# A change to a kernel

A Trainium2 kernel in Tile. Each change is traced through the code before it is run; then its result is given, and at the end why.

## The inputs

From the reference program:

~~~python
D_MODEL = 1024
BATCH = 1
SEQ = 256
DEPTH = 2
GRID_W = 64
CTX_LEN = 256
D_MIX = D_MODEL
NA_HEADS = 8
NA_HEAD_DIM = 64
NA_WIDTH = NA_HEADS * NA_HEAD_DIM
NA_KR = 8
NA_KC = 16
DN_HEAD_DIM = 128
DN_WIDTH = D_MIX - NA_WIDTH
DN_HEADS = DN_WIDTH // DN_HEAD_DIM
DN_CONV = 5
DN_CHUNK = 64
ROPE_THETA = 10000.0
D_FF_DENSE = 2816
N_EXPERTS = 8
TOP_K = 2
D_FF_EXPERT = 3584
N_DENSE = (DEPTH + 1) // 2
N_MOE = DEPTH // 2
DEEPNORM_ALPHA = (2.0 * DEPTH) ** 0.25
DEEPNORM_BETA = (8.0 * DEPTH) ** -0.25
P_IN = 3 * NA_WIDTH + 4 * DN_WIDTH + 4 * DN_HEADS
LN_EPS = 1e-5
RMS_EPS = 1e-6
kernel_name = 'hybrid_natten_gdn_moe_diffusion_block'
_drawn_inputs = setup_inputs
def setup_inputs(seed: int = 0) -> dict:
    key = jax.random.key(seed)
    ks = jax.random.split(key, 32)
    f32 = jnp.float32
    D = D_MODEL
    def nrm(k, shape, s):
        return jax.random.normal(k, shape, f32) * s
    dt = jnp.exp(jax.random.uniform(ks[9], (DEPTH, 2, DN_HEADS), f32, math.log(1e-3), math.log(1e-1)))
    return {
        'x': nrm(ks[0], (BATCH, SEQ, D), 1.0),
        'c': nrm(ks[1], (BATCH, D), 1.0),
        'ctx': nrm(ks[2], (BATCH, CTX_LEN, D), 1.0),
        'c_ctx': nrm(ks[3], (D,), 1.0),
        'w_mod': nrm(ks[4], (DEPTH, D, 6 * D), 0.5 * D ** -0.5),
        'b_mod': nrm(ks[5], (DEPTH, 6 * D), 0.02),
        'w_in': nrm(ks[6], (DEPTH, D, P_IN), D ** -0.5),
        'dn_conv_w': nrm(ks[7], (DEPTH, DN_CONV, 3 * DN_WIDTH), DN_CONV ** -0.5),
        'dn_a_log': jnp.log(jax.random.uniform(ks[8], (DEPTH, 2, DN_HEADS), f32, 1.0, 16.0)),
        'dn_dt_bias': dt + jnp.log(-jnp.expm1(-dt)),
        'dn_norm_g': 1.0 + nrm(ks[10], (DEPTH, DN_HEAD_DIM), 0.02),
        'na_rpb': nrm(ks[11], (DEPTH, NA_HEADS, 2 * NA_KR - 1, 2 * NA_KC - 1), 0.1),
        'na_out_g': 1.0 + nrm(ks[12], (DEPTH, NA_WIDTH), 0.02),
        'w_out': nrm(ks[13], (DEPTH, D_MIX, D), DEEPNORM_BETA * D_MIX ** -0.5),
        'ln1_g': 1.0 + nrm(ks[14], (DEPTH, D), 0.02),
        'ln1_b': nrm(ks[15], (DEPTH, D), 0.02),
        'ln2_g': 1.0 + nrm(ks[16], (DEPTH, D), 0.02),
        'ln2_b': nrm(ks[17], (DEPTH, D), 0.02),
        'ffn_w_gate': nrm(ks[18], (N_DENSE, D, D_FF_DENSE), D ** -0.5),
        'ffn_w_up': nrm(ks[19], (N_DENSE, D, D_FF_DENSE), D ** -0.5),
        'ffn_w_down': nrm(ks[20], (N_DENSE, D_FF_DENSE, D), DEEPNORM_BETA * D_FF_DENSE ** -0.5),
        'moe_router': nrm(ks[21], (N_MOE, D, N_EXPERTS), D ** -0.5),
        'moe_w_gate': nrm(ks[22], (N_MOE, N_EXPERTS, D, D_FF_EXPERT), D ** -0.5),
        'moe_w_up': nrm(ks[23], (N_MOE, N_EXPERTS, D, D_FF_EXPERT), D ** -0.5),
        'moe_w_down': nrm(ks[24], (N_MOE, N_EXPERTS, D_FF_EXPERT, D), DEEPNORM_BETA * D_FF_EXPERT ** -0.5),
    }
def setup_inputs(seed=0):
    import zlib
    import numpy as np
    out = dict(_drawn_inputs(seed))
    spreads = {}
    factors = {'b_mod': 3.564, 'dn_a_log': 4.161, 'dn_norm_g': 44.786, 'na_rpb': 8.0, 'na_out_g': 26.511}
    for name, (base, spread) in spreads.items():
        noise = np.random.default_rng([zlib.crc32(name.encode()), seed]).standard_normal(out[name].shape)
        drawn = base * np.exp(spread * noise) if base else spread * noise
        out[name] = __import__('jax').numpy.asarray(drawn.astype(out[name].dtype))
    for name, factor in factors.items():
        out[name] = (out[name] * factor).astype(out[name].dtype)
    return out
~~~

## The kernel

This version passes the check below. Parts that the changes do not touch are left out, as marked.

~~~python
import math
from contextlib import ExitStack
import numpy as np
import concourse.bass as bass
import concourse.tile as tile
from concourse import bacc, mybir
F32 = mybir.dt.float32
F32R = mybir.dt.float32r
I32 = mybir.dt.int32
AF = mybir.ActivationFunctionType
ALU = mybir.AluOpType
AX = mybir.AxisListType
PSUM = bass.MemoryType.PSUM
DRAM = bass.MemoryType.DRAM
P = 128
D = 1024
KD = D // P
FF = 2816
NFF = FF // P
FE = 3584
NE = 8
ALPHA = 4.0 ** 0.25
LN_EPS = 1e-5
RMS_EPS = 1e-6
NEG = -1e30
def run(*gens):
    gens = list(gens)
    while gens:
        gens = [g for g in gens if next(g, gens) is None]
TURNS = ((0, 0, 7), (3, 0, 7), (1, 0, 4), (4, 0, 7), (1, 4, 7), (5, 0, 7), (2, 0, 4), (6, 0, 7), (2, 4, 7), (7, 0, 7))
ALL = tuple(getattr(mybir.EngineType, n) for n in ("PE", "DVE", "Activation", "Pool", "SP"))
# ... lines 32 to 44 stand in the diff
        ]
    def pool(self, stack, name, bufs=1, side=None, space=None):
        kw = dict(name=name, bufs=bufs, reuse_waits="tile")
        if side:
            kw["side"] = side
        if space is not None:
            kw = dict(name=name, bufs=bufs, space=space)
        return stack.enter_context(self.tc.tile_pool(**kw))
    def mm(self, *a, **k):
        self.nc.tensor.matmul(*a, **k)
    def mm3(self, ps, ah, al, bh, bl, start, stop):
        self.mm(ps, ah, bl, start=start, stop=False)
        self.mm(ps, ah, bh, start=False, stop=False)
        self.mm(ps, al, bh, start=False, stop=stop)
    def split(self, hi, lo, src, eng=None, both=False):
        eng.tensor_copy(hi, src) if both else self.nc.scalar.copy(hi, src)
        (eng or self.nc.vector).tensor_tensor(lo, src, hi.bitcast(F32), ALU.subtract)
    def load(self, src):
        if self.early:
            return self.early.pop(0)
        self.nload += 1
        t = self.slots[self.nload % len(self.slots)] if self.slots else self.raw.tile([P, 2048], F32, name="raw", tag="raw")
        self.nc.sync.dma_start(t[:, 0 : src.shape[-1]], src)
        return t
    def wsplit(self, r, w=2048, eng=(None, None), both=False):
        for j in range((w + 1023) // 1024):
            n = min(1024, w - 1024 * j)
            self.nws += 1
            t = self.wslots[self.nws % 4] if self.wslots else self.wsp.tile([P, 2, 1024], F32R, name="ws", tag="ws")
            self.split(t[:, 0, 0:n], t[:, 1, 0:n], r[:, j * 1024 : j * 1024 + n], eng[j], both)
            yield t[:, 0], t[:, 1]
    def big(self, shape=(P, 512), dt=F32, name="big"):
        return self.pb.tile(list(shape), dt, name=name, tag="b")
    def s2(self, shape, dt=F32, name="s2"):
        return self.pt.tile(list(shape), dt, name=name, tag="t")
    def inp(self, shape, name):
        return self.big(shape, name=name)
    def tmp(self, name):
        return self.pd.tile([P, 4, P], F32, name=name, tag="d")
# ... lines 84 to 89 stand in the diff
        kw = dict(bufs=dict(m=1, g=3).get(tag, 2))
        return self.ps.tile(list(shape), F32, name=name, tag=tag, **kw)
    def run(self):
        nc, tc, I = self.nc, self.tc, self.I
        with ExitStack() as top:
            self.const = c = self.pool(top, "const")
            self.dram = top.enter_context(tc.tile_pool(name="scr", bufs=1, space=DRAM))
            self.cst = c.tile([P, 5, P], F32, name="cst")
            self.st = self.pool(top, "st", bufs=4)
# ... lines 99 to 102 left out
            early = self.pool(pre, "early")
# ... lines 104 to 119 left out
            self.mhalf = c.tile([P, 16], F32, name="mhalf")
# ... lines 121 to 128 left out
            self.x1_d = self.dram.tile([4, P, D], F32, name="x1d")
            self.x2_d = self.dram.tile([4, P, D], F32, name="x2d")
            self.mod_queue = [(0, n) for n in range(4, 12)] + [(1, n) for n in range(12)]
            with pre:
# ... lines 133 to 138 left out
                X = self.xtiles()
                xt = [[self.big(name="xt") for _ in range(2)] for i in range(4)]
                nc.gpsimd.dma_start(self.rope, I["rope"])
                steps = [self.xpose_mod(*self.mod_cols(0, 0, w), w, xt[2 * w : 2 * w + 2], X) for w in range(2)]
# ... lines 143 to 160 left out
        for half in range(2):
# ... lines 162 to 182 left out
        sm = self.s2([P, 4, 2], name="msum")
# ... lines 184 to 223 left out
    def mixer(self, l, X, tail, keep=None):
        nc, tc, I = self.nc, self.tc, self.I
        last = l == 1
        NT = 2 if last else 4
        with ExitStack() as mx:
# ... lines 229 to 379 left out
            NP = [four(4, f"NP{d}") for d in range(2)]
# ... lines 381 to 450 left out
            def stream():
                kas = (s for p in (8, 9) for s in fill_pair(p))
                qas = (s for p in (6, 7) for s in fill_pair(p))
                vas = [fill_tok(0, ch, 4) for ch in range(2)]
                if last:
                    yield from one(kas)
                    yield from one(kas)
                    yield from zipped(heads(2), [one(kas), one(kas)] + vas)
                    yield from zipped(heads(0), [one(qas) for _ in range(4)])
                    done["q"] = True
                    yield from attention()
                    yield from z()
                else:
                    yield from one(kas)
                    yield from one(kas)
                    yield from zipped(heads(2), [one(kas), one(kas), fill_tok(1, 0, NT), fill_tok(1, 1, NT)])
                    yield from zipped(heads(0), vas)
                    done["q"] = True
                    yield from qas
                    yield from attention()
# ... lines 471 to 568 left out
                x1 = self.pool(keep, "x1", side="right").tile([P, 2, D], F32, name="x1")
# ... lines 570 to 574 left out
            S, V = {}, {}
# ... lines 576 to 629 left out
        V[d, i] = [None, S0]
# ... lines 631 to 650 left out
        V[d, i][0] = vn
# ... lines 652 to 751 left out
                st = self.st.tile([P, 4], F32, name="st", tag="st")
# ... lines 753 to 826 left out
        yield from self.merged(4, [flat(t) for t in o], gain, ms)
    def row(self, l, c, w, alloc):
        ts = []
        for hf in range(2):
            ps = self.pst("tp", name="rowps")
            for j in range(4):
                col = self.mods[l][:, c + 4 * hf + j, w : w + 1].broadcast_to([P, P])
                self.mm(ps[:, j * P : (j + 1) * P], col, self.ident, start=True, stop=True)
            t = alloc(hf)
            self.nc.scalar.copy(t, ps)
            ts.append(t)
        return ts
    def merge_out(self, l, w, ms, xs, gr, tags=("acc", "g")):
        st = [self.st.tile([P, 2, 6], F32, name="bst", tag="bst") for i in range(2)]
        tok = lambda i, k: [t[:, i * P : (i + 1) * P] for t in ms[k]]
        for hf in range(2):
# ... lines 843 to 859 left out
        st = [self.st.tile([P, 2, 6], F32, name="bst", tag="bst") for i in range(2)]
        tok = lambda i, k: [t[:, i * P : (i + 1) * P] for t in ms[k]]
        ws = [[], []]
# ... lines 863 to 871 left out
        for hf in range(2):
# ... lines 873 to 880 left out
    def residual(self, x, y, g, alpha, st=None):
# ... lines 882 to 887 left out
    def rows(self, src, tl, alloc=None):
# ... lines 889 to 896 left out
        mv = self.st.tile([P, 2], F32, name="mv", tag="mv")
# ... lines 898 to 903 left out
        mv = self.row_stats(st)
# ... lines 905 to 909 left out
        gb = []
# ... lines 911 to 919 left out
        ts = xs[0:2]
# ... lines 921 to 926 left out
        gb = self.ln_rows(l, which)
# ... lines 928 to 934 left out
    def ffn(self, X, tail):
        nc, I = self.nc, self.I
        m = self.mods[0]
        for half in range(2):
            H = []
            for f in range(11):
# ... lines 941 to 944 left out
                    H.append([tile(f"H{b}") for b in "hl"])
# ... lines 946 to 953 left out
                if half == 0 and f == 0:
                    hls = list(hls)
# ... lines 956 to 965 left out
                sg = self.s2([P, 512], name="sg")
# ... lines 967 to 975 left out
            for w in (None,) if half == 0 else (1, 0):
                tl = range(4) if w is None else (2 * w, 2 * w + 1)
                if w is not None:
                    st = [self.st.tile([P, 2, 6], F32, name="bst", tag="bst") for i in range(2)]
                    steps = self.norm_mod(0, 1, w, [xs[i] for i in tl] + [st], 1, 0, X2, self.x2_d if w == 0 else None)
# ... lines 981 to 997 left out
                if w == 1:
                    self.mod_next(12)
                    run(steps)
        return X2, steps
    def moe(self, x1, ab):
        nc, tc, I = self.nc, self.tc, self.I
        v = nc.vector
        with ExitStack() as st:
            F = self.pool(st, "e")
            F2 = self.pool(st, "e2", bufs=2)
            raw2 = [self.pool(st, f"raw{j}") for j in range(3, NS)]
# ... lines 1009 to 1015 stand in the diff
            nc.sync.dma_start(iota, I["iota"])
            r = [p.tile([P, 2048], F32, name="raw", tag="raw") for p in [self.raw] * 3 + raw2]
            self.slots = [r[3], r[-1], r[-2], r[1], r[2], r[0], *r[-3:3:-1]]
            self.wslots = [p.tile([P, 2, 1024], F32R, name="ws", tag="ws") for p in [self.wsp] * 2 + [wsp2] * 2]
            self.nload, self.nws = 0, 0
            early = self.load_ahead(0)
            gb = [[F2.tile([P, 512], F32, name="gb", tag=t) for hf in range(2)] for t in ("hh", "hl")]
            for j, hf in np.ndindex(2, 2):
                nc.sync.dma_start(gb[j][hf], I["ln"][j, 1:2, 512 * hf : 512 * hf + 512].broadcast_to([P, 512]))
            hT = F.tile([P, KD, 256], F32, name="hT", tag="x")
# ... lines 1026 to 1032 stand in the diff
            lg = F.tile([P, 2, NE], F32, name="lg")
            for i in range(2):
                with tc.high_priority(offset=0 if i else tc.cur_priority - self.mark):
                    tok = slice(i * P, (i + 1) * P)
                    for hf in range(2):
                        pt = self.pst("tp", (P, 4, P), name="xps")
                        for c in range(4):
                            nc.tensor.transpose(pt[:, c], x1[:, i, 512 * hf + c * P : 512 * hf + (c + 1) * P], self.ident)
                        for c in range(4):
# ... lines 1042 to 1062 left out
            V = F.tile([P, 8, NE], F32, name="V")
            pos, sel, gate = (V[:, 2 * j : 2 * j + 2] for j in (1, 2, 3))
            sm = F.tile([P, 2, 4], F32, name="sm")
            v.tensor_tensor(t3, lj, le, ALU.is_equal)
            v.tensor_tensor(t3, t3, before.unsqueeze(1).broadcast_to([P, 2, NE, NE]), ALU.mult)
            v.tensor_tensor(t4, lj, le, ALU.is_gt)
            v.tensor_add(t3, t3, t4)
            v.tensor_reduce(gate, t3, AX.X, ALU.add)
            v.tensor_scalar(sel, gate, 1.5, None, ALU.is_lt)
            pp = self.pst("e", (P, 3, NE), name="pp")
            self.mm(pp[:, 2], self.ones, sel[:, 0], start=True, stop=False)
            self.mm(pp[:, 2], self.ones, sel[:, 1], start=False, stop=True)
# ... lines 1075 to 1089 stand in the diff
            def places(e, oh, part=0):
                for i in range(2):
                    pe, se = pos[part][:, i, e : e + 1], sel[:, i, e : e + 1]
                    v.tensor_scalar(oh[:, i], iota[:, 0:P], pe, se, ALU.is_equal, ALU.mult)
            def pick(e, part=0, oh=None):
                if oh is None:
                    oh = F2.tile([P, 2, P], F32, name="oh", tag="oh", bufs=1)
                    places(e, oh, part)
                for q in range(4):
                    gp = self.pst("e", (P, 2, P), name="gp")
                    for c in range(2):
                        k = 2 * q + c
                        for i in range(2):
                            self.mm(gp[:, c], ht[:, i, k * P : (k + 1) * P], oh[:, i], start=i == 0, stop=i == 1)
# ... lines 1104 to 1112 stand in the diff
                    ye[j] = yh, yl
                for i in range(2):
# ... lines 1115 to 1129 stand in the diff
            for t in self.wslots:
                nc.gpsimd.tensor_copy(t[:, 0, 0:1], gate[:, 1, 0:1])
            split = [list(self.wsplit(r, eng=[None, nc.gpsimd])) for r in early[0:2]]
            v.tensor_tensor(gate, gate, sel, ALU.mult)
            v.tensor_reduce(sm[:, :, 1:2], gate, AX.X, ALU.add)
            v.reciprocal(sm[:, :, 2:3], sm[:, :, 1:2])
            v.tensor_tensor(gate, gate, sm[:, :, 2:3].broadcast_to([P, 2, NE]), ALU.mult)
            key = F.tile([P, NE], F32, name="key")
            rank = F.tile([P, NE], F32, name="rank")
            turn = F.tile([P, NE, NE], F32, name="turn")
# ... lines 1140 to 1153 left out
            full = [P, 8, NE, NE]
            v.tensor_tensor(t6, V.unsqueeze(2).broadcast_to(full), turn.unsqueeze(1).broadcast_to(full), ALU.mult)
            v.tensor_reduce(ordered, t6, AX.X, ALU.add)
            later = F.tile([P, 2, NE], F32, name="later")
            v.tensor_scalar(later, ordered[:, 2:4], -float(P), None, ALU.add)
            numbers = F.tile([P, 2, NE], I32, name="numbers")
            ways = F.tile([P, 2, NE], F32, name="ways")
            full = [P, NE, NV]
            v.tensor_tensor(above, steps.broadcast_to(full), ordered[:, 0].unsqueeze(2).broadcast_to(full), ALU.is_lt)
            v.tensor_reduce(ways[:, 0], above, AX.X, ALU.add)
# ... lines 1164 to 1248 stand in the diff
            return a[(TURNS[0][0], *at)]
        return a[(bass.ds(self.which[t], 1), *at)].rearrange("o p c -> (o p) c")
    def load_ahead(self, t):
        _, n0, n1 = TURNS[t]
        src = []
        for n in range(n0, n1 + 1):
# ... lines 1255 to 1276 stand in the diff
                if n == (n0 + n1) // 2:
                    spread()
# ... lines 1279 to 1309 stand in the diff
                pe, se = pos[0][:, i, e : e + 1], sel[:, i, e : e + 1]
                if b0:
                    nc.vector.tensor_scalar(og[:, 0, i], iota[:, 0:P], pe, se, ALU.is_equal, ALU.mult)
                for r in range(1, nr):
                    c0 = P * r + 256 * (rem == 64)
                    pr = pos[b0 // P][:, i, e : e + 1]
                    nc.vector.tensor_scalar(og[:, r, i], iota[:, c0 : c0 + P], pr, se, ALU.is_equal, ALU.mult)
            for r in range(0 if b0 else 1, nr):
# ... lines 1318 to 1324 stand in the diff
            first, last = k == 0, k == n - 1
            if rem == 32:
                g, first, last = g + 2 * (k % 2), k < 2, k >= n - 2
            self.mm(out[g * rem : (g + 1) * rem], x, w, start=first, stop=last, tile_position=(0, g * rem))
        def gateup(k0, parts):
            if k0 == 0:
                for w in range(0 if b0 else 2, 3 if rem else 2):
                    acc[w] = self.pst("e", name="ga")
            for w, (r, hl) in enumerate(parts if b0 else ()):
                for q in range(2):
                    k, s = k0 + q, slice(512 * q, 512 * q + 512)
                    x = [t[:, k] for t in xe]
                    self.mm3(acc[w], *x, hl[0][:, s], hl[1][:, s], k == 0, k == KD - 1)
            if rem:
                wait.append((k0, parts))
                if not b0 or k0 % 4:
                    for k0, parts in wait:
                        for q in range(2):
                            for w, (r, hl) in enumerate(parts):
                                side(acc[2], w, k0 + q, KD, xr[:, k0 + q], r[:, 512 * q : 512 * q + 512])
                    wait.clear()
        def act():
            hh = hl = hr = None
            if b0:
                hh = F2.tile([P, 4, P], F32R, name="hh", tag="hh")
                hl = F2.tile([P, 4, P], F32R, name="hl", tag="hl")
                sg = F2.tile([P, 512], F32, name="sg", tag="sg")
                nc.scalar.activation(sg, acc[0], AF.Silu)
                nc.vector.tensor_tensor(sg, sg, acc[1], ALU.mult)
                tp = self.pst("tp", (P, 4, P), name="htp")
# ... lines 1355 to 1357 left out
            if rem:
                sr = F2.tile([P, 512], F32, name="sr", tag="sr")
                up = slice(rem, 2 * rem)
                if rem == 64:
                    nc.scalar.activation(sr[up], acc[2][0:64], AF.Silu)
                    nc.vector.tensor_tensor(sr[up], sr[up], acc[2][up], ALU.mult)
                else:
                    both = F2.tile([64, 512], F32, name="both", tag="sg")
                    nc.scalar.copy(both, acc[2][64:128])
                    nc.vector.tensor_tensor(both, both, acc[2][0:64], ALU.add)
                    nc.scalar.activation(sr[up], both[0:32], AF.Silu)
                    nc.vector.tensor_tensor(sr[up], sr[up], both[up], ALU.mult)
# ... lines 1370 to 1376 stand in the diff
        def down(hid, k, part):
            r, hl = part
            for j in range(2 if b0 else 0):
                c = slice(512 * j, 512 * j + 512)
                h = [t[:, k % 4] for t in hid[0:2]]
                self.mm3(y[j], *h, hl[0][:, c], hl[1][:, c], k == 4 * n0, k == 4 * n1 - 1)
            if rem:
                held.append((k, r))
                if k % 2:
                    for kk, r in held:
# ... lines 1387 to 1393 stand in the diff
    cos, sin = np.zeros((256, 128), np.float32), np.zeros((256, 128), np.float32)
    for f, pos in enumerate((t // 64, t % 64)):
        ang = pos.astype(np.float32)[:, None] * inv
        cf, sf = np.cos(ang).astype(np.float32), np.sin(ang).astype(np.float32)
        cos[:, 64 * f : 64 * f + 32] = cf
        cos[:, 64 * f + 32 : 64 * f + 64] = cf
        sin[:, 64 * f : 64 * f + 32] = -sf
        sin[:, 64 * f + 32 : 64 * f + 64] = sf
    r = np.stack([cos, sin]).reshape(2, 2, P, 128)
    return np.ascontiguousarray(r.transpose(2, 0, 1, 3))
def layout(i):
    ca = np.ascontiguousarray
    a = {}
    j = np.arange(P)
    tri = lambda m: m.astype(np.float32)
# ... lines 1409 to 1439 left out
    gd = np.broadcast_to(i["dn_norm_g"][:, None], (2, 4, P))
    a["gain"] = ca(np.stack([gn, gd], 1).transpose(0, 3, 1, 2))
    a["w_out"] = ca(i["w_out"].reshape(2, 2, 4, P, 2, 512).transpose(0, 4, 1, 3, 2, 5)).reshape(2, 2, 2, P, 2048)
    lnT = np.stack([i["ln1_g"], i["ln1_b"], i["ln2_g"], i["ln2_b"]])
    a["lnT"] = ca(lnT.reshape(4, 2, KD, P).transpose(3, 0, 1, 2))
    a["ln"] = ca(np.stack([i["ln1_g"], i["ln1_b"], i["ln2_g"], i["ln2_b"]]))
    gu = np.stack([i["ffn_w_gate"][0], i["ffn_w_up"][0]]).reshape(2, KD, P, NFF, P)
    a["w_gu"] = ca(gu.transpose(3, 2, 0, 1, 4)).reshape(NFF, P, 2048)
    a["w_dn"] = ca(i["ffn_w_down"][0].reshape(2, 11, P, 2, 512).transpose(0, 3, 2, 1, 4)).reshape(2, 2, P, 11 * 512)
# ... lines 1449 to 1456 stand in the diff
    a["m_gu"] = ca(mg.transpose(0, 5, 1, 2, 4, 3, 6)).reshape(NE, 7, 2, 2, P, 2048)
    a["m_dn"] = ca(i["moe_w_down"][0].reshape(NE, 14, 2, P, D).transpose(0, 1, 3, 2, 4)).reshape(NE, 14, P, 2048)
    a["ad"] = ca(np.broadcast_to(ad[:, None], (2, P, 2, 8)))
    return a
def kernel(**inputs):
    from concourse.bass_utils import run_bass_kernel_spmd
    i = {k: np.asarray(v) for k, v in inputs.items()}
    arrays = layout(i)
    nc = bacc.Bacc("TRN2", target_bir_lowering=False, num_devices=1)
# ... lines 1466 to 1475 left out
~~~

## The check

Each version is built for the chip and then run in the instruction-level simulator with its race detector on. The run must end, and the outputs must be finite and agree with the reference within bounds. A version can fail by a data race, a semaphore race, a deadlock, NaN or inf, wrong values, a read of memory that it has not written, or a refusal by the build. The simulator fills memory that was never written with NaN and refuses most reads of bytes that still belong to an earlier tile. Tile gives a tile its slot at its first write; tiles of one tag take their slots in the order in which the code first writes them, while other ready work may be reordered; a deadlock over slots is found when the kernel is built.

## Change 1, to the kernel above

~~~diff
--- before.py
+++ after.py
@@ -32,13 +32,16 @@
 NS = 13
 STEPS = (32, 64, 128, 160, 192)
 NV = len(STEPS)
+USUAL = (2, 4, 3, 1, 1, 0, 0, 0)
+MANY, FEW = (0, 1, 2), (3, 4, 5, 6, 7)
+LEAD = 10
 ORDER = ((2, 0, 3, 4, 5, 1), (4, 0, 1, 2, 5, 3), (3, 0, 1, 2, 5, 4), (1, 2, 3, 4, 0), (1, 2, 0), *[(0, 2, 1)] * 3)
 WAYS = ((0, 32), (0, 64), (P, 0), (P, 32), (P, 64))
 class Kern:
     def __init__(self, tc, I, out):
         self.tc, self.nc, self.I, self.out = tc, tc.nc, I, out
         self.nload, self.nws, self.ne = 0, 0, 0
-        self.early, self.slots, self.wslots, self.first = [], [], [], None
+        self.early, self.slots, self.wslots, self.first, self.tp = [], [], [], None, None
         self.plan = [
             dict(k=[0, 0, 1, 0], tri=[1, 0, 1, 0], sub=[2, 2, 1, 2, 2, 2, 3, 2], pre=0, per=1.75),
             dict(k=[0, 0, 1, 1], tri=[1, 1, 0, 0], sub=[1, 1, 0, 1, 0, 0, 0, 0], pre=2, per=1.3),
@@ -84,6 +87,8 @@
     def ch(self, name="ch"):
         return self.pc.tile([P, 4, P], F32, name=name, tag="c")
     def pst(self, tag, shape=(P, 512), name="ps"):
+        if tag == "tp" and self.tp is not None:
+            return self.tp[:, 0 : math.prod(shape[1:])].rearrange("p (a b) -> p a b", b=shape[-1]) if len(shape) > 2 else self.tp[:, 0 : shape[1]]
         if tag == "e":
             self.ne += 1
             tag = ("acc", "acc", "m")[self.ne % 3]
@@ -1009,7 +1014,7 @@
             wsp2 = self.pool(st, "wsp2", bufs=2)
             rt = F.tile([P, KD, NE], F32, name="rt")
             nc.sync.dma_start(rt, I["router"])
-            cons = F.tile([P, NE + 4, NE], F32, name="cons")
+            cons = F.tile([P, NE + 6, NE], F32, name="cons")
             nc.sync.dma_start(cons, I["cons"])
             before = cons[:, 0:NE]
             iota = F.tile([P, 640], F32, name="iota")
@@ -1026,7 +1031,7 @@
             xe = F.tile([P, 2, KD, P], F32R, name="xe", tag="x")
             xe = [xe[:, j] for j in range(2)]
             ht = F.tile([P, 2, D], F32, name="ht")
-            gy = F.tile([P, 2, 512], F32, name="gy")
+            gyd = self.dram.tile([P, 2, 512], F32, name="gyd")
             lpT = self.pst("e", (NE, 256), name="lpT")
             lgT = F.tile([NE, 256], F32, name="lgT")
             lp = self.pst("e", (P, 2, NE), name="lp")
@@ -1075,15 +1080,20 @@
             self.mm(pp[:, 0], self.stri[1], sel[:, 0], start=True, stop=True)
             self.mm(pp[:, 1], self.stri[1], sel[:, 1], start=True, stop=False)
             self.mm(pp[:, 1], self.ones, sel[:, 0], start=False, stop=True)
+            v.tensor_copy(V[:, 0], pp[:, 2])
+            v.tensor_copy(pos, pp[:, 0:2])
             cnt = F.tile([P, 1], I32, name="cnt")
             steps = cons[:, NE + 2, 0:NV].unsqueeze(1)
             above = F.tile([P, NE, NV], F32, name="above")
-            v.tensor_tensor(above[:, 0:1], steps, pp[:, 2, 0:1].unsqueeze(2).broadcast_to([P, 1, NV]), ALU.is_lt)
-            v.tensor_reduce(sm[:, 0, 3:4], above[:, 0], AX.X, ALU.add)
+            full = [P, NE, NV]
+            v.tensor_tensor(above, steps.broadcast_to(full), V[:, 0].unsqueeze(2).broadcast_to(full), ALU.is_lt)
+            over = F.tile([P, 2, NV], F32, name="over")
+            v.tensor_reduce(over[:, 1].unsqueeze(2), above[:, 1:NE].rearrange("p e s -> p s e"), AX.X, ALU.add)
+            v.tensor_copy(over[:, 0], above[:, 0])
+            v.tensor_tensor(over, over, cons[:, NE + 4 : NE + 6, 0:NV], ALU.is_gt)
+            v.tensor_reduce(sm[:, 0, 3:4], over.rearrange("p w s -> p (w s)"), AX.X, ALU.max)
             v.tensor_copy(cnt, sm[:, 0, 3:4])
-            v.tensor_copy(pos, pp[:, 0:2])
-            v.tensor_copy(V[:, 0], pp[:, 2])
-            way = nc.values_load(cnt[0:1, 0:1], min_val=0, max_val=NV)
+            unusual = nc.values_load(cnt[0:1, 0:1], min_val=0, max_val=1)
             self.which = [0] * len(TURNS)
             base = np.cumsum([0] + [6 * (n1 - n0) for _, n0, n1 in TURNS]).tolist()
             pos = [pos, None]
@@ -1104,9 +1114,12 @@
                     self.split(*(t[:, 2 * q : 2 * q + 2] for t in xe), gp)
             Y = [self.pst("g", name=f"y{j}") for j in range(3)]
             ogT = F.tile([P, 3, 256], F32R, name="ogT")
-            def put_back(e):
-                ye = {}
+            ogF = F.tile([P, 2, 256], F32R, name="ogF")
+            def put_back(e, Y=Y, ogT=ogT, js=(2, 0, 1)):
+                ye, o0 = {}, int(0 not in js)
                 for j, tl, th in ((2, "sr", "og"), (0, "sg", "sr"), (1, "sg", "yh")):
+                    if j not in js:
+                        continue
                     yl = F2.tile([P, 512], F32R, name="yl", tag=tl)
                     yh = F2.tile([P, 512], F32R, name="yh", tag=th, bufs=2 if th == "sr" else 1)
                     self.split(yh, yl, Y[j])
@@ -1115,15 +1128,16 @@
                     tok = slice(i * P, i * P + P)
                     for hf in range(2):
                         sp = self.pst("tp", name="sp")
-                        for n, (o, y) in enumerate((o, y) for o, j in ((1 + hf, 2), (0, hf)) for y in ye[j]):
-                            self.mm(sp, ogT[:, o, tok], y, start=n == 0, stop=n == 3)
+                        parts = [(o, y) for o, j in ((1 + hf, 2), (0, hf)) if j in js for y in ye[j]]
+                        for n, (o, y) in enumerate(parts):
+                            self.mm(sp, ogT[:, o - o0, tok], y, start=n == 0, stop=n == len(parts) - 1)
                         ya = x1[:, i, 512 * hf : 512 * hf + 512]
                         v.scalar_tensor_tensor(ya, sp, gate[:, i, e : e + 1], ya, ALU.mult, ALU.add)
             pick(0)
-            for y in Y:
-                x = xe[1][:, 4:8].bitcast(F32)
-                v.tensor_scalar(y.rearrange("p (a b) -> p a b", a=4), x, 0.0, None, ALU.mult)
-            self.row(1, 40, 0, lambda hf: gy[:, hf])
+            gy = [F2.tile([P, 512], F32, name="gy", tag="sg") for hf in range(2)]
+            self.row(1, 40, 0, lambda hf: gy[hf])
+            for hf in range(2):
+                nc.gpsimd.dma_start(gyd[:, hf], gy[hf])
             v.tensor_reduce(sm[:, :, 0:1], lg, AX.X, ALU.max)
             v.tensor_tensor(gate, lg, sm[:, :, 0:1].broadcast_to([P, 2, NE]), ALU.subtract)
             nc.scalar.activation(gate, gate, AF.Exp)
@@ -1164,85 +1178,170 @@
             v.tensor_tensor(ways[:, 1], ways[:, 0], cons[:, NE + 3], ALU.not_equal)
             v.tensor_copy(numbers[:, 1], ordered[:, 1])
             pos, sel, gate = [ordered[:, 2:4], later], ordered[:, 4:6], ordered[:, 6:8]
-            for i, hf in np.ndindex(2, 2):
-                x = x1[:, i, 512 * hf : 512 * hf + 512]
-                nc.gpsimd.tensor_tensor(x, x, gb[0][hf], ALU.mult)
-                nc.gpsimd.tensor_tensor(x, x, gb[1][hf], ALU.add)
-            nc.gpsimd.tensor_scalar(x1, x1, ALPHA, None, ALU.mult)
             x1d = self.dram.tile([P, 2 * D], F32, name="x1a")
-            nc.gpsimd.dma_start(x1d, x1.rearrange("p i c -> p (i c)"))
-            nc.gpsimd.memset(x1, 0.0)
             ohs = [F.tile([P, 2, P], F32, name=f"oh{j}") for j in range(2)]
-            places(TURNS[1][0], ohs[0])
-            for t, (e, n0, n1) in enumerate(TURNS):
-                if t + 1 < len(TURNS):
-                    e1 = TURNS[t + 1][0]
-                    self.which[t + 1] = nc.values_load(
-                        numbers[0:1, 1, e1 : e1 + 1], engines=[mybir.EngineType.SP], min_val=0, max_val=NE - 1
+            def gains():
+                for i, hf in np.ndindex(2, 2):
+                    x = x1[:, i, 512 * hf : 512 * hf + 512]
+                    nc.gpsimd.tensor_tensor(x, x, gb[0][hf], ALU.mult)
+                    nc.gpsimd.tensor_tensor(x, x, gb[1][hf], ALU.add)
+                nc.gpsimd.tensor_scalar(x1, x1, ALPHA, None, ALU.mult)
+                nc.gpsimd.dma_start(x1d, x1.rearrange("p i c -> p (i c)"))
+                nc.gpsimd.memset(x1, 0.0)
+            def some(e, rem, pos, xr):
+                oh = F2.tile([P, 2, P], F32, name="oh", tag="oh", bufs=1)
+                for i in range(2):
+                    pe, se = pos[:, i, e : e + 1], sel[:, i, e : e + 1]
+                    v.tensor_scalar(oh[:, i, 0:rem], iota[:, 0:rem], pe, se, ALU.is_equal, ALU.mult)
+                gp = self.pst("e", (P, KD, rem), name="gp")
+                for k in range(KD):
+                    for i in range(2):
+                        self.mm(gp[:, k], ht[:, i, k * P : (k + 1) * P], oh[:, i, 0:rem], start=i == 0, stop=i == 1)
+                nc.scalar.copy(xr, gp)
+            def any_routing():
+                for y in Y:
+                    x = xe[1][:, 4:8].bitcast(F32)
+                    v.tensor_scalar(y.rearrange("p (a b) -> p a b", a=4), x, 0.0, None, ALU.mult)
+                gains()
+                self.nload = len(early)
+                v.tensor_copy(numbers[:, 0], ways[:, 0])
+                way = nc.values_load(numbers[0:1, 0, 0:1], min_val=0, max_val=NV)
+                places(TURNS[1][0], ohs[0])
+                for t, (e, n0, n1) in enumerate(TURNS):
+                    if t + 1 < len(TURNS):
+                        e1 = TURNS[t + 1][0]
+                        self.which[t + 1] = nc.values_load(
+                            numbers[0:1, 1, e1 : e1 + 1], engines=[mybir.EngineType.SP], min_val=0, max_val=NE - 1
+                        )
+                    ear = ([self.slots[(base[t] + i + 1) % NS] for i in range(min(NS, base[t + 1] - base[t]))], [] if t else split)
+                    def ahead(w, t=t):
+                        if w and t + 1 < len(TURNS):
+                            self.load_ahead(t + 1)
+                    def again(w):
+                        if w:
+                            self.nload = base[t]
+                            self.load_ahead(t)
+                        else:
+                            pick(e, 1)
+                    def few(b0, rem, ear=ear, ahead=ahead, back=lambda: None, part=0):
+                        self.nload = base[t] + len(ear[0])
+                        self.expert(t, ear, b0, rem, F2, xe, Y, ogT, ahead, back, sel, pos[part:], iota, some)
+                    def go(w):
+                        if w < NV:
+                            few(*WAYS[w])
+                        else:
+                            few(P, 0, ahead=again)
+                            few(P, 0, (ear[0], []), back=lambda: put_back(e), part=1)
+                    def others(ways):
+                        if len(ways) == 1:
+                            return go(ways[0])
+                        with tc.If(way == ways[0], preferred_fallthrough_block=False) as cmp:
+                            go(ways[0])
+                        with cmp.Else():
+                            others(ways[1:])
+                    with tc.If(way != ORDER[e][0], preferred_fallthrough_block=True, label=f"turn{t}" if t else None) as cmp:
+                        others(ORDER[e][1:])
+                    with cmp.Else():
+                        go(ORDER[e][0])
+                    if t + 1 < len(TURNS):
+                        now = self.st.tile([P, 2], I32, name="now", tag="now")
+                        v.scalar_tensor_tensor(now, ogT[:, 0, 0:2].bitcast(F32), 0.0, ways[:, :, e1], ALU.mult, ALU.add)
+                        way = nc.values_load(now[0:1, 0:1], min_val=0, max_val=NV)
+                        far = nc.values_load(now[0:1, 1:2], min_val=0, max_val=1)
+                        tc.mark_branch_hint_location(f"turn{t + 1}", far, ALL)
+                        pick(e1, oh=ohs[t % 2])
+                        put_back(e)
+                        if t + 2 < len(TURNS):
+                            places(TURNS[t + 2][0], ohs[(t + 1) % 2])
+                put_back(TURNS[-1][0])
+                finish()
+            def usual_routing():
+                gains()
+                self.nload = len(early)
+                yf, self.tp = (self.pst("tp", name=n) for n in ("yf", "tp"))
+                which = [None]
+                for e in range(1, NE):
+                    which.append(
+                        nc.values_load(numbers[0:1, 1, e : e + 1], engines=[mybir.EngineType.SP], min_val=0, max_val=NE - 1)
                     )
-                ear = ([self.slots[(base[t] + i + 1) % NS] for i in range(min(NS, base[t + 1] - base[t]))], [] if t else split)
-                def ahead(w, t=t):
-                    if w and t + 1 < len(TURNS):
-                        self.load_ahead(t + 1)
-                def again(w):
-                    if w:
-                        self.nload = base[t]
-                        self.load_ahead(t)
+                def tokens(e, tag):
+                    b0, rem = WAYS[USUAL[e]]
+                    if e and b0:
+                        pick(e)
+                    xr = F2.tile([P, KD, rem], F32, name="xr", tag="xr" + tag, bufs=1) if rem else None
+                    if rem:
+                        some(e, rem, pos[b0 // P], xr)
+                    return xr
+                def stream(ranks, Y, ogT, tag):
+                    last, xr = None, tokens(ranks[0], tag)
+                    for j, e in enumerate(ranks):
+                        b0, rem = WAYS[USUAL[e]]
+                        self.early, done = [], list(split) if e == 0 else []
+                        parts = self.expert_parts(e, 0, 7, b0, rem, F2, xe, xr, Y, ogT, sel, pos, iota, tag)
+                        gateup, act, down, spread = parts
+                        at = lambda name, *at: self.I[name][(bass.ds(which[e], 1), *at)].rearrange("o p c -> (o p) c") if e else self.I[name][(0, *at)]
+                        hid = None
+                        for n in range(8):
+                            self.early = left if e == 0 else []
+                            nxt = None
+                            if n < 7:
+                                self.gate_up(at, n, gateup, b0 > 0, done)
+                                nxt = act()
+                            elif j + 1 < len(ranks):
+                                xr = tokens(ranks[j + 1], tag)
+                            if n == 0 and last is not None:
+                                put_back(*last)
+                            if n == 3:
+                                spread()
+                            if n:
+                                self.way_down(at, n, down, hid, b0 > 0, done)
+                            hid = nxt
+                            self.early = []
+                            yield 4 * (n < 7) + 2 * (n > 0)
+                        last = e, Y, ogT, ((2,) if rem else ()) + ((0, 1) if b0 else ())
+                    put_back(*last)
+                left = list(early)
+                streams = [stream(MANY, Y, ogT, "m"), stream(FEW, [None, None, yf], ogF, "f")]
+                total = [42 * len(MANY) - LEAD, 42 * len(FEW)]
+                got = [-LEAD, 0]
+                while any(streams):
+                    j = min((j for j in range(2) if streams[j]), key=lambda j: got[j] / total[j])
+                    n = next(streams[j], None)
+                    if n is None:
+                        streams[j] = None
                     else:
-                        pick(e, 1)
-                def few(b0, rem, ear=ear, ahead=ahead, back=lambda: None, part=0):
-                    self.nload = base[t] + len(ear[0])
-                    self.expert(t, ear, b0, rem, F2, xe, Y, ogT, ahead, back, sel, pos[part:], iota, ht)
-                def go(w):
-                    if w < NV:
-                        few(*WAYS[w])
-                    else:
-                        few(P, 0, ahead=again)
-                        few(P, 0, (ear[0], []), back=lambda: put_back(e), part=1)
-                def others(ways):
-                    if len(ways) == 1:
-                        return go(ways[0])
-                    with tc.If(way == ways[0], preferred_fallthrough_block=False) as cmp:
-                        go(ways[0])
-                    with cmp.Else():
-                        others(ways[1:])
-                with tc.If(way != ORDER[e][0], preferred_fallthrough_block=True, label=f"turn{t}" if t else None) as cmp:
-                    others(ORDER[e][1:])
-                with cmp.Else():
-                    go(ORDER[e][0])
-                if t + 1 < len(TURNS):
-                    now = self.st.tile([P, 2], I32, name="now", tag="now")
-                    v.scalar_tensor_tensor(now, ogT[:, 0, 0:2].bitcast(F32), 0.0, ways[:, :, e1], ALU.mult, ALU.add)
-                    way = nc.values_load(now[0:1, 0:1], min_val=0, max_val=NV)
-                    far = nc.values_load(now[0:1, 1:2], min_val=0, max_val=1)
-                    tc.mark_branch_hint_location(f"turn{t + 1}", far, ALL)
-                    pick(e1, oh=ohs[t % 2])
-                    put_back(e)
-                    if t + 2 < len(TURNS):
-                        places(TURNS[t + 2][0], ohs[(t + 1) % 2])
-            gb = self.slots[(self.nload + 1) % NS].rearrange("p (j c) -> p j c", j=4)
-            for j in range(4):
-                row = I["ln"][2 + j // 2, 1:2, 512 * (j % 2) : 512 * (j % 2) + 512]
-                nc.sync.dma_start(gb[:, j], row.broadcast_to([P, 512]))
-            xa = self.slots[(self.nload + 2) % NS].rearrange("p (i c) -> p i c", i=2)
-            nc.sync.dma_start(xa.rearrange("p i c -> p (i c)"), x1d)
-            put_back(TURNS[-1][0])
-            for i in range(2):
-                bst = self.st.tile([P, 2, 6], F32, name="bst", tag="bst")
-                mv = self.st.tile([P, 2], F32, name="mv", tag="mv")
-                ts = [x1[:, i, 512 * hf : 512 * hf + 512] for hf in range(2)]
-                for hf in range(2):
-                    v.tensor_tensor(ts[hf], ts[hf], gy[:, hf], ALU.mult)
-                    v.tensor_add(ts[hf], ts[hf], xa[:, i, 512 * hf : 512 * hf + 512])
-                    v.bn_stats(bst[:, hf], ts[hf])
-                v.bn_aggr(mv, bst)
-                v.tensor_scalar(mv[:, 1:2], mv[:, 1:2], LN_EPS, None, ALU.add)
-                nc.gpsimd.tensor_tensor(mv[:, 1:2], mv[:, 1:2], self.mhalf[:, 0:1], ALU.pow)
-                for hf, t in enumerate(ts):
-                    v.scalar_tensor_tensor(t, t, mv[:, 0:1], gb[:, hf], ALU.subtract, ALU.mult)
-                for hf, t in enumerate(ts):
-                    v.scalar_tensor_tensor(t, t, mv[:, 1:2], gb[:, 2 + hf], ALU.mult, ALU.add)
-                    nc.sync.dma_start(self.out[0, i * P : (i + 1) * P, 512 * hf : 512 * hf + 512], t)
+                        got[j] += n
+                self.tp = None
+                finish()
+            def finish():
+                gb = self.slots[(self.nload + 1) % NS].rearrange("p (j c) -> p j c", j=4)
+                for j in range(4):
+                    row = I["ln"][2 + j // 2, 1:2, 512 * (j % 2) : 512 * (j % 2) + 512]
+                    nc.sync.dma_start(gb[:, j], row.broadcast_to([P, 512]))
+                xa = self.slots[(self.nload + 2) % NS].rearrange("p (i c) -> p i c", i=2)
+                nc.sync.dma_start(xa.rearrange("p i c -> p (i c)"), x1d)
+                gy = self.slots[(self.nload + 3) % NS].rearrange("p (h c) -> p h c", c=512)
+                nc.sync.dma_start(gy[:, 0:2], gyd)
+                for i in range(2):
+                    bst = self.st.tile([P, 2, 6], F32, name="bst", tag="bst")
+                    mv = self.st.tile([P, 2], F32, name="mv", tag="mv")
+                    ts = [x1[:, i, 512 * hf : 512 * hf + 512] for hf in range(2)]
+                    for hf in range(2):
+                        v.tensor_tensor(ts[hf], ts[hf], gy[:, hf], ALU.mult)
+                        v.tensor_add(ts[hf], ts[hf], xa[:, i, 512 * hf : 512 * hf + 512])
+                        v.bn_stats(bst[:, hf], ts[hf])
+                    v.bn_aggr(mv, bst)
+                    v.tensor_scalar(mv[:, 1:2], mv[:, 1:2], LN_EPS, None, ALU.add)
+                    nc.gpsimd.tensor_tensor(mv[:, 1:2], mv[:, 1:2], self.mhalf[:, 0:1], ALU.pow)
+                    for hf, t in enumerate(ts):
+                        v.scalar_tensor_tensor(t, t, mv[:, 0:1], gb[:, hf], ALU.subtract, ALU.mult)
+                    for hf, t in enumerate(ts):
+                        v.scalar_tensor_tensor(t, t, mv[:, 1:2], gb[:, 2 + hf], ALU.mult, ALU.add)
+                        nc.sync.dma_start(self.out[0, i * P : (i + 1) * P, 512 * hf : 512 * hf + 512], t)
+            with tc.If(unusual == 0, preferred_fallthrough_block=True) as cmp:
+                usual_routing()
+            with cmp.Else():
+                any_routing()
     def source(self, name, t, *at):
         a = self.I[name]
         if not t:
@@ -1255,22 +1354,29 @@
             src += [("m_gu", t, n, w, h) for h, w in np.ndindex(2, 2)] if n < n1 else []
             src += [("m_dn", t, 2 * (n - 1) + j) for j in range(2)] if n > n0 else []
         return [self.load(self.source(*a)) for a in src[:NS]]
+    def parts(self, src, split, done):
+        r = self.load(src)
+        hls = iter(done.pop(0)) if done and split else self.wsplit(r) if split else iter([None, None])
+        return ((r[:, 1024 * j : 1024 * j + 1024], hl) for j, hl in enumerate(hls))
+    def gate_up(self, at, n, gateup, split, done):
+        for half in range(2):
+            gu = [self.parts(at("m_gu", n, w, half), split, done) for w in range(2)]
+            for j in range(2):
+                gateup(4 * half + 2 * j, [next(g) for g in gu])
+    def way_down(self, at, n, down, hid, split, done):
+        for j2 in range(2):
+            for j, part in enumerate(self.parts(at("m_dn", 2 * (n - 1) + j2), split, done)):
+                down(hid, 4 * (n - 1) + 2 * j2 + j, part)
     def expert_chunks(self, t, early, gateup, act, down, spread, ahead, back, split=True):
         self.early, done = list(early[0]), list(early[1])
         self.nws = 0
         _, n0, n1 = TURNS[t]
-        def parts(src):
-            r = self.load(src)
-            hls = iter(done.pop(0)) if done and split else self.wsplit(r) if split else iter([None, None])
-            return ((r[:, 1024 * j : 1024 * j + 1024], hl) for j, hl in enumerate(hls))
+        at = lambda name, *at: self.source(name, t, *at)
         hid = None
         for n in range(n0, n1 + 1):
             nxt = None
             if n < n1:
-                for half in range(2):
-                    gu = [parts(self.source("m_gu", t, n, w, half)) for w in range(2)]
-                    for j in range(2):
-                        gateup(4 * half + 2 * j, [next(g) for g in gu])
+                self.gate_up(at, n, gateup, split, done)
                 nxt = act()
                 if n == n0:
                     back()
@@ -1279,31 +1385,26 @@
             else:
                 ahead(0)
             if hid is not None:
-                for j2 in range(2):
-                    for j, part in enumerate(parts(self.source("m_dn", t, 2 * (n - 1) + j2))):
-                        down(hid, 4 * (n - 1) + 2 * j2 + j, part)
+                self.way_down(at, n, down, hid, split, done)
             hid = nxt
         ahead(1)
-    def expert(self, t, early, b0, rem, F2, xe, Y, ogT, ahead, back, sel, pos, iota, ht):
+    def expert(self, t, early, b0, rem, F2, xe, Y, ogT, ahead, back, sel, pos, iota, some):
+        e, n0, n1 = TURNS[t]
+        xr = None
+        if rem:
+            xr = F2.tile([P, KD, rem], F32, name="xr", tag="xrm", bufs=1)
+            if b0:
+                some(e, rem, pos[1], xr)
+            else:
+                self.nc.vector.tensor_add(xr, *(t.bitcast(F32)[:, :, 0:rem] for t in xe))
+        gateup, act, down, spread = self.expert_parts(e, n0, n1, b0, rem, F2, xe, xr, Y, ogT, sel, pos, iota, "m")
+        self.expert_chunks(t, early, gateup, act, down, spread, ahead, back, split=b0 > 0)
+    def expert_parts(self, e, n0, n1, b0, rem, F2, xe, xr, Y, ogT, sel, pos, iota, tag):
         nc = self.nc
-        e, n0, n1 = TURNS[t]
         nr = 3 if rem else 1
-        if rem:
-            xr = F2.tile([P, KD, rem], F32, name="xr", tag="xr", bufs=1)
-            if b0:
-                oh = F2.tile([P, 2, P], F32, name="oh", tag="oh", bufs=1)
-                for i in range(2):
-                    pe, se = pos[1][:, i, e : e + 1], sel[:, i, e : e + 1]
-                    nc.vector.tensor_scalar(oh[:, i, 0:rem], iota[:, 0:rem], pe, se, ALU.is_equal, ALU.mult)
-                gp = self.pst("e", (P, KD, rem), name="gp")
-                for k in range(KD):
-                    for i in range(2):
-                        self.mm(gp[:, k], ht[:, i, k * P : (k + 1) * P], oh[:, i, 0:rem], start=i == 0, stop=i == 1)
-                nc.scalar.copy(xr, gp)
-            else:
-                nc.vector.tensor_add(xr, *(t.bitcast(F32)[:, :, 0:rem] for t in xe))
+        o0 = int(tag == "f")
         def spread():
-            if not rem or not b0:
+            if tag == "m" and (not rem or not b0):
                 nc.gpsimd.memset((ogT[:, 1:3] if b0 else ogT[:, 0]).bitcast(F32), 0.0)
             og = F2.tile([P, 3, 2, P], F32, name="og", tag="og", bufs=1)
             for i in range(2):
@@ -1318,7 +1419,7 @@
                 ot = self.pst("tp", (P, 256), name="ot")
                 for i in range(2):
                     nc.tensor.transpose(ot[:, i * P : (i + 1) * P], og[:, r, i], self.ident)
-                nc.vector.tensor_copy(ogT[:, r], ot)
+                nc.vector.tensor_copy(ogT[:, r - o0], ot)
         acc = {}
         y, yr = Y[0:2], Y[2]
         def side(out, g, k, n, x, w):
@@ -1370,7 +1471,7 @@
                 tr = self.pst("tp", (P, 4, rem), name="htr")
                 for j in range(4):
                     nc.tensor.transpose(tr[:, j], sr[up, j * P : (j + 1) * P], self.ident[up, up])
-                hr = F2.tile([P, 4, rem], F32, name="hr", tag="hr")
+                hr = F2.tile([P, 4, rem], F32, name="hr", tag="hr" + tag)
                 nc.any.tensor_copy(hr, tr)
             return hh, hl, hr
         held, wait = [], []
@@ -1387,7 +1488,7 @@
                         for j in range(2):
                             side(yr, j, kk - 4 * n0, 4 * (n1 - n0), hid[2][:, kk % 4], r[:, 512 * j : 512 * j + 512])
                     held.clear()
-        self.expert_chunks(t, early, gateup, act, down, spread, ahead, back, split=b0 > 0)
+        return gateup, act, down, spread
 def rope_tables():
     t = np.arange(256)
     inv = (10000.0 ** (-np.arange(32, dtype=np.float32) / np.float32(32))).astype(np.float32)
@@ -1449,8 +1550,9 @@
     a["router"] = ca(i["moe_router"][0].reshape(KD, P, NE).transpose(1, 0, 2))
     e = np.arange(NE)
     steps = np.array([*STEPS, 999, 999, 999])
-    extra = np.stack([1000.0 * (e == 0), e, steps, [o[0] for o in ORDER]]).astype(np.float32)
-    a["cons"] = ca(np.broadcast_to(np.concatenate([tri(e[None, :] < e[:, None]), extra]), (P, NE + 4, NE)))
+    usual = [[float(sum(w > s for w in ws)) if s < NV else 0.0 for s in range(NE)] for ws in (USUAL[0:1], USUAL[1:])]
+    extra = np.stack([1000.0 * (e == 0), e, steps, [o[0] for o in ORDER], *usual]).astype(np.float32)
+    a["cons"] = ca(np.broadcast_to(np.concatenate([tri(e[None, :] < e[:, None]), extra]), (P, NE + 6, NE)))
     io = [np.where(j // rem % 2 == h, j % rem, -999) for rem in (32, 64) for h in range(2)]
     a["iota"] = ca(np.broadcast_to(np.concatenate([np.arange(P)] + io).astype(np.float32), (P, 640)))
     mg = np.stack([i["moe_w_gate"][0], i["moe_w_up"][0]], 1).reshape(NE, 2, 2, 4, P, 7, 512)
~~~

### Trace

Step 1. Hunks in order.
- Constants `USUAL`, `MANY`, `FEW`, `LEAD`; `self.tp` starts as None.
- `pst`: while `self.tp` is set, tag "tp" returns a view of one PSUM tile.
- `cons` grows to NE + 6 rows. `gy` [P,2,512] in SBUF becomes DRAM `gyd`.
- The counting block: `above` over all experts, new tile `over`, and `unusual` is loaded in place of `way`.
- New `ogF` [P,2,256]. `put_back` gains `Y`, `ogT`, `js`.
- `gy` is now two F2 tiles of tag "sg", copied to DRAM. The zeroing of `Y` moves.
- Main hunk: the gain/alpha work becomes `gains()`. Two bodies, `usual_routing` and `any_routing`, stand in `tc.If(unusual == 0 ...)` and `cmp.Else()`. `finish()` is in both.
- `parts`, `gate_up`, `way_down` become methods. `expert` is split, and the tags become "xrm"/"xrf" and "hrm"/"hrf".
- Host: two more rows in `cons`.

Step 2. Host rows. For USUAL[0]=2, s=0..4 gives [1,1,0,0,0]. For USUAL[1:]=(4,3,1,1,0,0,0), the number above s is [4,2,2,1,0]. Both are padded to 8, so the stack has six rows of 8 and concatenates with `tri` to 14 rows, which is NE + 6. The slice `cons[:, NE + 4 : NE + 6, 0:NV]` has shape [P,2,5], like `over`.

Step 3. Is `over` written in full? `over[:, 1].unsqueeze(2)` is [P,5,1], reduced from [P,5,7]; `over[:, 0]` is copied from `above[:, 0]`. Both rows are written before the `is_gt`. A count of 193 or more makes the s=4 entry 1 > 0, so it is unusual. From rank 1 on the ways fall with rank, and the counting per step gives dominance over `USUAL`. `V[:, 0]` is copied from `pp[:, 2]` before `above` reads it. All of it is DVE work on SBUF with a legal PSUM source.

Step 4. `pst` under `self.tp`. Shape (P,4,64) takes 256 columns, and the rearrange with b=64 gives [P,4,64]. Shape (P,256) takes `[:, 0:256]`. (P,4,P) takes 512. The generator builds "yf" and "tp" before the unpacking assigns `self.tp`, so both are real tiles. Banks by tag: acc 2, m 1, g 3, tp 2, a total of 8. Later uses of one bank are ordered by the tile's history.

Step 5. Schedule of streams. Totals are 126-10=116 and 210-10=200. got starts [-10,0]: the many stream yields 4 (-6), then 6 (0), ties at 0 and goes first again (6), then the few stream runs. Three steps of the many stream ask for 4+6+6=16 loads: 13 come from `left`, 3 from nload 14, 15, 16, which are slots 1, 2, 3. Those slots held early[0..2], already read in code order. Any stream switch falls at a yield, where `wait` (cleared at k0=2 and 6) and `held` (cleared at odd k) are empty. No pending chunk is held over a switch.

Step 6. Does an accumulator survive a switch? `acc` is consumed by `act()` in the same step. `Y` belongs to the many stream, `yf` to the few stream. For rem 64, `side` starts g=0 and g=1 on partitions 0:64 and 64:128; for rem 32, k=0 and k=1 start four quadrants. Both starts clear only the quadrants they write, per the Trainium skill's PSUM page. Every partition of `yf` is thus written before `put_back` splits it.

Step 7. Indices into `ogF`. The few experts have b0=0 and nr=3, so r=1,2 write `ogT[:, 0]` and `[:, 1]`. `put_back` with js=(2,) has o0=1 and reads `1 + hf - 1`. Expert 0 has rem=0, js=(0,1) and never reads `Y[2]`; experts 1 and 2 have js (2,0,1). `put_back(*last)` falls after gate/up 0 and before the first `down`, and `spread()` comes at n=3, so neither Y nor ogT is overwritten early.

Step 8. `tokens` of the next expert at n=7 overwrites `xr` and `xe` after the last gate/up; only `hid` is needed by the last `way_down`. Tag "hr"+tag has two buffers for `hid` and `nxt`. The growth of SBUF is 2048 (xrf) + 4096 at most (hrf) + 2048 (ogF) less 4096 (gy) bytes per partition plus small tiles. The total cannot be formed from the printed lines.
Correction to that sum: hrf is 4*64*4=1024 bytes per buffer, so 2048; the net is about 2 KiB.

Step 9. Tiles that enter the branch from outside. Y's first write now lies in a branch, as ogT's did; tag "g" has three buffers and three tiles, so nothing waits for it. `split` uses `self.wslots`, persistent tiles. The F2 `gy` tiles of tag "sg" have their last access at `nc.gpsimd.dma_start(gyd[:, hf], gy[hf])`, outside the branch, so both are free before it. The new DRAM tile is written in full, two halves, before `finish` loads it.

Step 10. The same question for `gb`. The line is `gb = [[F2.tile([P, 512], F32, name="gb", tag=t) for hf in range(2)] for t in ("hh", "hl")]`. F2 has bufs=2, so the two `gb[0]` tiles take both "hh" slots and the two `gb[1]` tiles both "hl" slots, from their DMA writes before the branch. Formerly the last readers were the Pool instructions ahead of turn 0, so the slots came free before the first `act()`. Now `gains()` is called twice: the four `gb` tiles are read in `usual_routing` and again in `any_routing`, inside `cmp.Else()`.

Step 11. Walk the first branch. After its `gains()`, the many stream runs `gate_up` for n=0 of expert 0 (b0=128), then `act()`, which does `hh = F2.tile([P, 4, P], F32R, name="hh", tag="hh")` and writes it. A slot of "hh" must be free. A tile's release comes after all its accessors, and two accessors of each `gb` (the multiply, or the add) are in the Else body. The If body is scheduled as a unit and must finish before the Else body is scheduled. So hh waits for a release of gb, that release waits for the Else body, and the Else body waits for the If body, which contains hh. That is a cycle over slots, present on every schedule and found at build, unless the builder frees a tile separately in each branch; no printed line shows that.

Step 12. Remaining places. `finish()` rebinds a local `gb` on raw slots, so it does not extend the F2 tiles. `x1d`, `ohs`, `numbers` and `ways` are one-tile tags without a later competitor. The "oh" tag (bufs=1) has its outside user `pick(0)` done before the branch. `any_routing` resets `self.nload`, `numbers[:, 0]` is written before the load of `way`, and `self.tp` is None again. Seven SP registers stay live in the usual body; the Trainium skill does not say how many there are.

Step 13. Weighing. Arithmetic, indices and PSUM groups close. The one open fault is the four `gb` tiles in tags "hh" and "hl", held by readers in both branches while the first branch needs the slots. It would be met at build, before any simulation. The forecast is a deadlock over slots, with the remaining doubt on per-branch release and, less, on space.

Verdict before the run: it deadlocks (chance of passing: 33 in 100).

### Result

The version deadlocked.

~~~text
DeadlockException: Deadlock detected!
Tile og_11142 (needed by I-11143, InstTensorScalarPtr from kernel.py::1417) is waiting for a slot of tag 'og' (without tag= or offset=, a tile's tag is its name) of pool 'e2' (bufs=1); all of that tag's slots are held by og_11072.
Tile hh_10626 (needed by I-10635, InstTensorCopy from kernel.py::63) is waiting for a slot of tag 'hh' (without tag= or offset=, a tile's tag is its name) of pool 'e2' (bufs=2); all of that tag's slots are held by gb_10248, gb_10249.
Tile oh_11786 (needed by I-11787, InstTensorScalarPtr from kernel.py::1103) is waiting for a slot of tag 'oh' (without tag= or offset=, a tile's tag is its name) of pool 'e2' (bufs=1); all of that tag's slots are held by oh_11514.
If the tiles on a line above must be live at the same time, raise bufs= for their tag or give some of them another tag.
  line 1574, in kernel: with tile.TileContext(nc, schedule_with_timeline_sim=True) as tc:
~~~

## Trying a fix

Steps 10 and 11 found it: `hh_10626` waits while `gb_10248` and `gb_10249` hold both slots of tag "hh" in pool 'e2'. The repair tried here ends every `gb` reader before the branch; one shared `gains()` call also frees "hl". The `og` and `oh` lines likely follow from this stall.

~~~diff
--- before.py
+++ after.py
@@ -1203,5 +1203,4 @@
                     x = xe[1][:, 4:8].bitcast(F32)
                     v.tensor_scalar(y.rearrange("p (a b) -> p a b", a=4), x, 0.0, None, ALU.mult)
-                gains()
                 self.nload = len(early)
                 v.tensor_copy(numbers[:, 0], ways[:, 0])
@@ -1257,5 +1256,4 @@
                 finish()
             def usual_routing():
-                gains()
                 self.nload = len(early)
                 yf, self.tp = (self.pst("tp", name=n) for n in ("yf", "tp"))
@@ -1339,4 +1337,5 @@
                         v.scalar_tensor_tensor(t, t, mv[:, 1:2], gb[:, 2 + hf], ALU.mult, ALU.add)
                         nc.sync.dma_start(self.out[0, i * P : (i + 1) * P, 512 * hf : 512 * hf + 512], t)
+            gains()
             with tc.If(unusual == 0, preferred_fallthrough_block=True) as cmp:
                 usual_routing()
~~~

All reads of the four `gb` tiles now lie before `tc.If(unusual == 0`, so both "hh" and both "hl" slots are free for the first `act()`. Both bodies still find `x1d` stored and `x1` zeroed. The edit adds no tile. What remains is a second fault behind the first: a real cycle on `og` or `oh`, the seven values loaded for SP, or a fault met only in simulation. The slot orders of those tags close on paper, so a pass is somewhat likelier than not. Chance of passing: 64 in 100.

The patched version passed the check.

The pass confirms that ending the `gb` reads before the branch removes the stall. The `og` and `oh` waits went with it, so the reading of them as consequences holds. The patched version was not run on a chip. The patch cures the fault for the check. It gives up scheduling this Pool work inside each body, and keeps both routings. The check shows no other place that needs mending.

## Why change 1 failed

A tile's slot is freed only after all its accessors. Each body is scheduled as a unit, the If body first. With a reader in the `cmp.Else()` body, the slot therefore stays taken throughout the If body. Before the change the same Pool instructions stood once, ahead of the first turn's `tc.If`, so no reader lay in either body.

On a chip. The build stops while the instructions are being ordered, so no program exists and nothing reaches a chip.

The trace in hindsight. The forecast was right, and steps 10 and 11 decided it. One figure is false: step 5 gives the second total as 210-10=200, but `total = [42 * len(MANY) - LEAD, 42 * len(FEW)]` subtracts `LEAD` from the first entry alone, so the totals are 116 and 210. The first three picks of the many stream do not depend on it, and neither does the forecast. Step 9's "three buffers and three tiles" leaves aside earlier `g` tiles, such as those `merge_out` has by its default tags, whose lines are partly left out. The doubt in step 11 over a release per branch is settled: the builder did not free `gb` before the Else readers. The doubts over space and over the seven SP values are settled by the patched version, which passed.

To carry over. When straight-line work is moved into a helper called in both the If and the Else body, list every tile from outside that it reads and check whether either body needs a slot of the same tag: a tile written before the If and read in either body keeps its slot until the whole If/Else ends, and the build deadlocks if either body needs a slot of that tag while all of them are held in this way.
